# A change to a kernel

A Trainium2 kernel in Tile for eight cores. Each change is traced through the code before it is run; then its result is given, and at the end why.

## The inputs

From the reference program:

~~~python
D_MODEL = 1024
BATCH = 1
SEQ = 512
DEPTH = 1
CHUNK = 64
HEAD_DIM = 64
H_SB = 8
H_CH = 8
W_SB = H_SB * HEAD_DIM
W_CH = H_CH * HEAD_DIM
MIX_WIDTH = W_SB + W_CH
LOOKBACK = 8
BAND = (LOOKBACK + 1) * CHUNK
REL_CLIP = 128
Q_BLOCK = 128
D_FF = 2816
PLE_DIM = 256
EPS = 1e-6
NEG_INF = -1e30
kernel_name = "hybrid_stickbreak_chunkattn_macaron_block"
_drawn_inputs = setup_float32
def setup_float32(seed: int = 0) -> dict:
    key = jax.random.key(0)
    ks = jax.random.split(key, 24)
    f32 = jnp.float32
    def w(k, shape, fan_in):
        return jax.random.normal(k, shape, f32) * (fan_in ** -0.5)
    def gain(k, n):
        return 1.0 + 0.05 * jax.random.normal(k, (DEPTH, n), f32)
    return {
        "x": jax.random.normal(ks[0], (BATCH, SEQ, D_MODEL), f32),
        "p": jax.random.normal(ks[1], (DEPTH, BATCH, SEQ, PLE_DIM), f32),
        "g_ffn1_pre": gain(ks[2], D_MODEL),
        "g_ffn1_post": gain(ks[3], D_MODEL),
        "w_ffn1_gate": w(ks[4], (DEPTH, D_MODEL, D_FF), D_MODEL),
        "w_ffn1_up": w(ks[5], (DEPTH, D_MODEL, D_FF), D_MODEL),
        "w_ffn1_down": w(ks[6], (DEPTH, D_FF, D_MODEL), D_FF),
        "g_mix_pre": gain(ks[7], D_MODEL),
        "g_mix_post": gain(ks[8], D_MODEL),
        "w_in": w(ks[9], (DEPTH, D_MODEL, 3 * MIX_WIDTH), D_MODEL),
        "g_out_sb": gain(ks[10], W_SB),
        "g_out_ch": gain(ks[11], W_CH),
        "rel_bias": 0.02 * jax.random.normal(ks[12], (DEPTH, H_CH, 2 * REL_CLIP + 1), f32),
        "w_out": w(ks[13], (DEPTH, MIX_WIDTH, D_MODEL), MIX_WIDTH),
        "g_ffn2_pre": gain(ks[14], D_MODEL),
        "g_ffn2_post": gain(ks[15], D_MODEL),
        "w_ffn2_gate": w(ks[16], (DEPTH, D_MODEL, D_FF), D_MODEL),
        "w_ffn2_up": w(ks[17], (DEPTH, D_MODEL, D_FF), D_MODEL),
        "w_ffn2_down": w(ks[18], (DEPTH, D_FF, D_MODEL), D_FF),
        "w_ple_proj": w(ks[19], (DEPTH, PLE_DIM, D_MODEL), PLE_DIM),
        "w_ple_gate": w(ks[20], (DEPTH, D_MODEL, D_MODEL), D_MODEL),
        "g_ple_post": gain(ks[21], D_MODEL),
    }
def setup_float32(seed=0):
    import zlib
    import numpy as np
    out = dict(_drawn_inputs(seed))
    spreads = {}
    factors = {'rel_bias': 8.0, 'g_ffn2_pre': 2.837, 'g_ffn2_post': 4.064, 'g_ple_post': 2.999}
    for name, (base, spread) in spreads.items():
        noise = np.random.default_rng([zlib.crc32(name.encode()), seed]).standard_normal(out[name].shape)
        drawn = base * np.exp(spread * noise) if base else spread * noise
        out[name] = __import__('jax').numpy.asarray(drawn.astype(out[name].dtype))
    for name, factor in factors.items():
        out[name] = (out[name] * factor).astype(out[name].dtype)
    return out
def setup_inputs():
    return {k: jnp.asarray(v).astype(jnp.bfloat16) for k, v in setup_float32(0).items()}
~~~

## The kernel

This version passes the check below.

~~~python
import numpy as np
import ml_dtypes
import concourse.bass as bass
from concourse import mybir
BF = mybir.dt.bfloat16
F32 = mybir.dt.float32
A = mybir.ActivationFunctionType
OP = mybir.AluOpType
AX = mybir.AxisListType
ET = mybir.EngineType
ALL8 = ("core_a", "core_b", "hbm")
GROUPS = [list(range(8))]
EPS = 1e-6
NEG = -1e30
def input_shard_spec():
    return {
        "w_ffn1_gate": (None, None, ALL8),
        "w_ffn1_up": (None, None, ALL8),
        "w_ffn1_down": (None, ALL8, None),
        "w_ffn2_gate": (None, None, ALL8),
        "w_ffn2_up": (None, None, ALL8),
        "w_ffn2_down": (None, ALL8, None),
        "rel_bias": (None, ALL8, None),
    }
def _consts():
    p = np.arange(128)
    ident = (p[:, None] == p[None, :]).astype(np.float32)
    sel = np.zeros((128, 2, 32), np.float32)
    for m in range(2):
        for q in range(128):
            sel[q, m, m * 16 + q % 16] = 1.0
    negl = -(p[:, None] >= p[None, :]).astype(np.float32)
    negones = -np.ones((128, 128), np.float32)
    maskneg = np.where(p[:, None] >= p[None, :], NEG, 0.0).astype(np.float32)
    anti = ident[:, ::-1].copy()
    blk2 = (p[:, None] // 64 == np.arange(2)[None, :]).astype(np.float32) / 512.0
    late = np.concatenate([sel.reshape(128, 64), negl, negones, maskneg, anti, blk2], axis=1)
    quad = (p[:, None] % 32 == p[None, :] % 32).astype(np.float32) / 1024.0
    return ident.astype(ml_dtypes.bfloat16), late.astype(ml_dtypes.bfloat16), quad
def kernel(tc, ins, outs):
    nc = tc.nc
    early_np, late_np, quad_np = _consts()
    early_d = nc.inline_tensor(early_np, name="kearly")
    late_d = nc.inline_tensor(late_np, name="klate")
    quad_d = nc.inline_tensor(quad_np, name="kquad")
    brow_d = nc.dram_tensor("bias_row", [1, 640], BF, kind="Internal")
    x = ins["x"][0]
    PE = nc.tensor
    DV = nc.vector
    AC = nc.scalar
    GP = nc.gpsimd
    SP = nc.sync
    def mm(out, lhsT, rhs, start, stop, free=False):
        return PE.matmul(out, lhsT=lhsT, rhs=rhs, start=start, stop=stop, skip_group_check=free)
    with tc.sbuf_pool(name="sb", bufs=1) as sb, tc.sbuf_pool(name="wk", bufs=2) as wk, \
            tc.psum_pool(name="ps", bufs=8) as ps, \
            tc.manual_schedule(engines={ET.PE, ET.Activation, ET.DVE, ET.Pool}):
        def bank(shape=(128, 512), dt=F32):
            return ps.tile(list(shape), dt, name="bank", tag="bank")
        def gate_on(dma, inst):
            tc.add_manual_dep(
                dma.ins, inst.ins.name,
                mybir.DependencyInfo(mybir.DependencyClass.Sync, mybir.DependencyReason.DATA),
                reason="weights after",
            )
        recv = {f: [sb.tile([128, 1024], BF, name=f"recv{f}{m}") for m in range(4)] for f in (1, 2)}
        ua = {f: [[sb.tile([128, 8, 4, 32], BF, name=f"ua{f}{T}{kh}") for kh in range(2)] for T in range(2)] for f in (1, 2)}
        oa = [sb.tile([128, 8, 32], BF, name=f"oa{T}") for T in range(2)]
        og_ = [sb.tile([128, 8, 256], BF, name=f"oall{T}") for T in range(2)]
        shared = [t[:] for f in (1, 2) for t in recv[f]] + [t[:] for f in (1, 2) for l in ua[f] for t in l]
        shared += [t[:] for t in oa] + [t[:] for t in og_]
        dz = sb.tile([128, 512], BF, name="dz")
        DV.memset(dz[:], 0.0)
        tiny = sb.tile([1, 2], F32, name="tiny")
        DV.memset(tiny[:], 0.0)
        mhalf = sb.tile([128, 2], F32, name="mhalf")
        DV.memset(mhalf[:], -0.5)
        brow = sb.tile([1, 640], BF, name="brow")
        DV.memset(brow[:], 0.0)
        def warm(n):
            b = bank()
            for _ in range(n):
                mm(b[:], dz[:, 0:128], dz[:], True, True)
        def table(func):
            AC.activation(tiny[:, 1:2], tiny[:, 0:1], func)
        xt = [sb.tile([128, 1024], BF, name=f"xt{j}") for j in range(4)]
        xperm = x.rearrange("(H s m a) d -> H m s a d", H=2, s=8, m=2, a=16)
        w1g = sb.tile([128, 8, 352], BF, name="w1g")
        w1u = sb.tile([128, 8, 352], BF, name="w1u")
        gv = ins["w_ffn1_gate"][0].rearrange("(k p) f -> p k f", p=128)
        uv = ins["w_ffn1_up"][0].rearrange("(k p) f -> p k f", p=128)
        early = sb.tile([128, 128], BF, name="early")
        late = sb.tile([128, 578], BF, name="late")
        gst = sb.tile([8, 128], BF, name="gst")
        gst2 = sb.tile([24, 128], BF, name="gst2")
        def grow(q, dst, n, w):
            return q.dma_start(out=dst, in_=ins[n][0].rearrange("(k p) -> k p", p=w))
        SP.dma_start(out=xt[0][:], in_=xperm[0, 0])
        AC.dma_start(out=early[:], in_=early_d[:, :])
        grow(GP, gst[:], "g_ffn1_pre", 128)
        SP.dma_start(out=xt[1][:], in_=xperm[0, 1])
        table(A.Silu)
        AC.dma_start(out=w1g[:, 0:4, :], in_=gv[:, 0:4, :])
        SP.dma_start(out=w1u[:, 0:4, :], in_=uv[:, 0:4, :])
        for j in (2, 3):
            SP.dma_start(out=xt[j][:], in_=xperm[1, j - 2])
        SP.dma_start(out=w1g[:, 4:8, :], in_=gv[:, 4:8, :])
        SP.dma_start(out=w1u[:, 4:8, :], in_=uv[:, 4:8, :])
        ident = early[:, 0:128]
        sel = late[:, 0:64].rearrange("p (m t) -> p m t", m=2)
        negl = late[:, 64:192]
        negones = late[:, 192:320]
        maskneg = late[:, 320:448]
        anti = late[:, 448:576]
        blk2 = late[:, 576:578]
        wd = {f: sb.tile([128, 3, 1024], BF, name=f"w{f}d") for f in (1, 2)}
        def load_down(f, after=None):
            w = ins[f"w_ffn{f}_down"][0]
            ds = [SP.dma_start(out=wd[f][:, 0:2, :], in_=w[0:256, :].rearrange("(k p) d -> p k d", p=128)),
                  SP.dma_start(out=wd[f][0:96, 2, :], in_=w[256:352, :])]
            if after is not None:
                for d in ds:
                    gate_on(d, after)
        load_down(1)
        SP.dma_start(out=late[:], in_=late_d[:, :])
        quad = sb.tile([128, 128], F32, name="quad")
        SP.dma_start(out=quad[:], in_=quad_d[:, :])
        gpost = {}
        def load_gpost(n):
            t = sb.tile([128, 256], BF, name=n)
            g = ins[n][0]
            for q in range(4):
                SP.dma_start(out=t[32 * q:32 * q + 32, :],
                             in_=bass.AP(g.tensor, g.offset + 256 * q, [[0, 32], [1, 256]]))
            gpost[n] = t
        pid = SP.partition_id()
        xo = [sb.tile([128, 256], BF, name=f"xo{T}") for T in range(2)]
        for T in range(2):
            if T == 1:
                load_gpost("g_ffn1_post")
            for q in range(4):
                SP.dma_start(out=xo[T][32 * q:32 * q + 32, :], in_=x[bass.ds(pid * 32 + 256 * T, 32), 256 * q:256 * q + 256])
        for i, n in enumerate(("g_mix_pre", "g_ffn2_pre")):
            grow(SP, gst2[8 * i:8 * i + 8, :], n, 128)
        grow(SP, gst2[16:24, 0:64], "g_out_sb", 64)
        grow(SP, gst2[16:24, 64:128], "g_out_ch", 64)
        rbrow = sb.tile([1, 257], BF, name="rbrow")
        SP.dma_start(out=rbrow[:], in_=ins["rel_bias"][0])
        win = sb.tile([128, 8, 6, 64], BF, name="win")
        wiv = ins["w_in"][0].rearrange("(k p) (b c) -> p k b c", p=128, b=6)
        for b, dst in enumerate((0, 2, 4, 1, 3, 5)):
            SP.dma_start(out=win[:, :, dst, :], in_=wiv[:, :, b, bass.ds(pid * 64, 64)])
        winf = win[:].rearrange("p k b d -> p k (b d)")
        for n in ("g_mix_post", "g_ffn2_post", "g_ple_post"):
            load_gpost(n)
        ptok = sb.tile([64, 256], BF, name="ptok")
        for T in range(2):
            SP.dma_start(out=ptok[32 * T:32 * T + 32, :], in_=ins["p"][0, 0][bass.ds(pid * 32 + 256 * T, 32), :])
        wo = sb.tile([128, 8, 1024], BF, name="wo")
        wov = ins["w_out"][0].rearrange("(h r d) n -> h d r n", h=2, r=8)
        def load_wo(rh, after):
            for h in range(2):
                gate_on(SP.dma_start(out=wo[64 * h:64 * h + 64, 4 * rh:4 * rh + 4, :], in_=wov[h, :, 4 * rh:4 * rh + 4, :]), after)
        gT = sb.tile([128, 32], F32, name="gT")
        xT = sb.tile([128, 8, 512], BF, name="xT")
        warm(9)
        gps = bank((128, 8), BF)
        PE.transpose(gps[:], gst[:], ident[0:8, 0:8])
        def rs_pow(e, name, n=1):
            r = wk.tile([128, n], F32, name=name)
            GP.tensor_tensor(r[:], e, mhalf[:, 0:n], OP.pow)
            return r
        def stat_tile(j):
            sa = wk.tile([128, 1], F32, name=f"xsa{j}")
            sc = wk.tile([128, 1], F32, name=f"xsc{j}")
            ja = wk.tile([128, 512], BF, name="xja")
            jc = wk.tile([128, 512], BF, name="xjc")
            AC.activation(ja[:], xt[j][:, 0:512], A.Square, accum_out=sa[:])
            DV.scalar_tensor_tensor(jc[:], xt[j][:, 512:1024], 1.0, xt[j][:, 512:1024], OP.mult, OP.mult, accum_out=sc[:])
            e = wk.tile([128, 1], F32, name=f"xe{j}")
            DV.tensor_scalar(e[:], sa[:], sc[:], 1024 * EPS, OP.add, OP.add)
            return rs_pow(e[:], f"xr{j}")
        def diag_tile(j, r):
            dg = wk.tile([128, 128], BF, name=f"xdg{j}")
            DV.tensor_scalar(dg[:], ident, r[:], 32.0, OP.mult, OP.mult)
            return dg
        def turn_tile(j, dg):
            dst = xT[:, :, 128 * j:128 * j + 128]
            for hh in range(2):
                tp = bank((128, 4, 128))
                for k in range(4):
                    kk = 4 * hh + k
                    mm(tp[:, k, :], xt[j][:, 128 * kk:128 * kk + 128], dg[:], True, True)
                if hh == 0:
                    DV.tensor_tensor(dst[:, 0:4, :], tp[:], gT[:, 0:4].unsqueeze(2).to_broadcast([128, 4, 128]), OP.mult)
                else:
                    for k in range(4):
                        AC.activation(dst[:, 4 + k, :], tp[:, k, :], A.Copy, scale=gT[:, 4 + k:5 + k])
        rs = [stat_tile(j) for j in range(2)]
        dgs = [diag_tile(j, rs[j]) for j in range(2)]
        DV.tensor_copy(gT[:, 0:8], gps[:])
        for j in range(2):
            turn_tile(j, dgs[j])
        rs += [stat_tile(j) for j in (2, 3)]
        dgs += [diag_tile(j, rs[j]) for j in (2, 3)]
        MT = ((0, 128), (128, 128), (256, 96))
        hid = {f: sb.tile([128, 3, 512], BF, name=f"hid{f}", tag="hid") for f in (1, 2)}
        part = [sb.tile([128, 1024], BF, name=f"part{m}", tag=f"part{m}") for m in range(4)]
        gate = {}
        with tc.collective(replica_groups=GROUPS, shared_outs=shared, sems=24) as cc:
            sems = iter(cc.sems)
            def send(dst, src, **pat):
                s = next(sems)
                inc = cc.remote_dma_broadcast_einops(dst, src, remote_sem=s, **pat)
                return s, inc
            def land(token, dst):
                cc.wait_inc(token[0], token[1], acquire=[dst])
            def ffn_up(f, T, rhs_of, wg, wu, mid=None):
                bs = [bank() for _ in MT]
                for k in range(8):
                    for m, (c0, cn) in enumerate(MT):
                        for g, w in enumerate((wg, wu)):
                            i = mm(bs[m][0:cn, 256 * g:256 * g + 256], w[:, k, c0:c0 + cn], rhs_of(k),
                                   k == 0 and g == 0, k == 7, free=True)
                            gate.setdefault((f, T, k), i)
                    for fn in (mid or {}).get(k, ()):
                        fn()
                h = hid[f]
                for m, (c0, cn) in enumerate(MT):
                    s = wk.tile([128, 256], BF, name="silu")
                    AC.activation(s[0:cn, :], bs[m][0:cn, 0:256], A.Silu)
                    dst, a, b = h[0:cn, m, 256 * T:256 * T + 256], s[0:cn, :], bs[m][0:cn, 256:512]
                    if f == 2:
                        dst = dst.rearrange("p (mm s a) -> p s mm a", mm=2, s=8)
                        a, b = (z.rearrange("p (s mm a) -> p s mm a", mm=2, s=8) for z in (a, b))
                    DV.tensor_tensor(dst, a, b, OP.mult)
            def ffn_down(f, m, split):
                for h in range(2):
                    b = bank()
                    for k, (c0, cn) in enumerate(MT):
                        i = mm(b[:], hid[f][0:cn, k, 128 * m:128 * m + 128], wd[f][0:cn, k, 512 * h:512 * h + 512], k == 0, k == 2)
                        gate.setdefault((f, "down", m), i)
                    c = slice(512 * h, 512 * h + 512)
                    if h == 0:
                        DV.tensor_copy(part[m][:, c], b[:])
                    else:
                        AC.activation(part[m][:, c], b[:], A.Copy)
                    if split or h == 1:
                        c = c if split else slice(0, 1024)
                        land(send(recv[f][m][:, c], part[m][:, c], rearrange="R (S a) c -> S (R a) c"), recv[f][m][:, c])
            def sumsq(src, name, scale=1.0, out=None):
                s = out if out is not None else wk.tile([128, 1], F32, name=name)[:]
                junk = wk.tile([128, 256], BF, name="rjunk")
                AC.activation(junk[:], src, A.Square, scale=scale, accum_out=s)
                return s
            def fold(f, T, cb):
                for j in range(2):
                    for q in range(4):
                        mm(cb[32 * q:32 * q + 32, 0:256], sel[:, j, :], recv[f][2 * T + j][:, 256 * q:256 * q + 256],
                           j == 0, j == 1, free=True)
            def chain(T, src, cb, gp, resid, nm, weight, ssx, hold, first=None):
                if first is not None:
                    first()
                st = wk.tile([128, 3], F32, name="st3")
                if ssx is not None:
                    DV.tensor_scalar(st[:, 2:3], ssx, 256 * EPS, None, OP.add)
                ss = sumsq(src, "rss", 1.0 / weight)
                t = wk.tile([128, 256], F32, name="pn_t")
                DV.tensor_tensor(t[:], src, gp[:], OP.mult)
                yield
                rb = cb[:, 256:257]
                mm(rb, quad[:], ss, True, True, free=True)
                e = wk.tile([128, 1], F32, name="ne")
                DV.tensor_scalar(e[:], rb, EPS / weight ** 2, None, OP.add)
                r = rs_pow(e[:], "nr")
                h = sb.tile([128, 256], BF, name=f"{nm}{T}")
                hold["h"] = h
                if ssx is None:
                    DV.scalar_tensor_tensor(h[:], t[:], r[:], resid, OP.mult, OP.add)
                    return
                sumsq(t[:], "", out=st[:, 0:1])
                r2 = wk.tile([128, 1], F32, name="r2")
                DV.reciprocal(r2[:], e[:])
                junk2 = wk.tile([128, 256], BF, name="rjunk3")
                DV.scalar_tensor_tensor(junk2[:], t[:], 2.0, resid, OP.mult, OP.mult, accum_out=st[:, 1:2])
                yield
                sbk = cb[:, 260:263]
                mm(sbk, quad[:], st[:], True, True, free=True)
                s3 = wk.tile([128, 3], F32, name="s3")
                DV.tensor_copy(s3[:], sbk)
                d3 = wk.tile([128, 1], F32, name="d3")
                DV.tensor_scalar(d3[:], s3[:, 0:1], r2[:], s3[:, 2:3], OP.mult, OP.add)
                q = wk.tile([128, 1], F32, name="q2")
                DV.tensor_scalar(q[:], s3[:, 1:2], r[:], d3[:], OP.mult, OP.add)
                rr = rs_pow(q[:], "nr2")
                DV.scalar_tensor_tensor(h[:], t[:], r[:], resid, OP.mult, OP.add)
                d = wk.tile([128, 128], BF, name="diag")
                DV.tensor_scalar(d[:], ident, rr[:], None, OP.mult)
                hold["d"] = d
                yield
            def turn_h(h, d, cb):
                for j in range(2):
                    mm(cb[:, 256 + 128 * j:384 + 128 * j], h[:, 128 * j:128 * j + 128], d, True, True, free=True)
                return cb[:, 256:512].rearrange("p (j q t) -> p q j t", j=2, q=4)
            def gather(f, T, hold, cb, g0):
                pT = turn_h(hold["h"], hold["d"][:], cb)
                u = sb.tile([128, 4, 2, 32], BF, name=f"u{f}{T}")
                g = gT[:, g0:g0 + 8].rearrange("p (q j) -> p q j", q=4).unsqueeze(3)
                for kh in range(2):
                    qs = slice(2 * kh, 2 * kh + 2)
                    DV.tensor_tensor(u[:, qs], pT[:, qs], g[:, qs].to_broadcast([128, 2, 2, 32]), OP.mult)
                    land(send(ua[f][T][kh][:].rearrange("p r k t -> p r (k t)"),
                              u[:, qs].rearrange("p q j t -> p (q j t)"), repeat="R p f -> S p R f"), ua[f][T][kh][:])
            def hsq(h, name):
                s = sb.tile([128, 1], F32, name=name)
                return sumsq(h[:], "", out=s[:])
            qT = sb.tile([128, 512], BF, name="qT")
            kT = sb.tile([128, 512], BF, name="kT")
            v = sb.tile([128, 4, 128], BF, name="v")
            def qkv(T):
                qb, kv = bank((128, 256)), bank()
                for kh in range(2):
                    for k in range(4 * kh, 4 * kh + 4):
                        rhs = ua[1][T][kh][:, :, k % 4, :]
                        i = mm(qb[:], winf[:, k, 0:128], rhs, k == 0, k == 7)
                        gate.setdefault(("qkv", T, kh), i)
                        mm(kv[:, 0:256], winf[:, k, 128:256], rhs, k == 0, k == 7, free=True)
                    if kh == 1:
                        yield
                    for k in range(4 * kh, 4 * kh + 4):
                        for r in range(8):
                            p0 = 32 * (r % 4)
                            c0 = 256 + 128 * (r // 4)
                            mm(kv[p0:p0 + 32, c0:c0 + 128], ua[1][T][kh][:, r, k % 4, :], winf[:, k, 256:384],
                               False, k == 7, free=True)
                    if kh == 0:
                        yield
                c = slice(256 * T, 256 * T + 256)
                AC.activation(qT[:, c], qb[:], A.Copy, scale=0.125)
                DV.tensor_copy(kT[:, c], kv[:, 0:256])
                DV.tensor_copy(v[:, 2 * T:2 * T + 2, :].rearrange("p a b -> p (a b)"), kv[:, 256:512])
            btile = sb.tile([128, 512], BF, name="btile")
            def attention(T, S):
                nkt = 2 * T + 2
                qlo, qhi = 256 * T, 256 * T + 256
                zb = [bank() for _ in range(T + 1)]
                off = {}
                for kt in range(nkt):
                    off[kt] = (kt // 2, 256 * (kt % 2))
                q0 = {kt: max(qlo, 128 * kt) for kt in range(nkt)}
                def zreg(kt, a=None):
                    b, o = off[kt]
                    a = q0[kt] if a is None else a
                    return zb[b][:, o + a - q0[kt]:o + qhi - q0[kt]]
                def sreg(t, kt, a=None, b=None):
                    o = 512 * off[kt][0] + off[kt][1]
                    a = q0[kt] if a is None else a
                    b = qhi if b is None else b
                    return t[:, o + a - q0[kt]:o + b - q0[kt]]
                qts = (2 * T + 1, 2 * T)
                if T == 0:
                    cbk = bank()
                    creg = {1: cbk[:, 0:256], 0: cbk[:, 256:384]}
                else:
                    creg = {qt: bank()[:, 0:128 * qt + 128] for qt in qts}
                sbz = list(reversed(range(nkt)))
                chz = list(qts)
                for i in range(max(len(sbz), len(chz))):
                    if i < len(sbz):
                        kt = sbz[i]
                        mm(zreg(kt), kT[0:64, 128 * kt:128 * kt + 128], qT[0:64, q0[kt]:qhi],
                           kt % 2 == 1, False, free=True)
                    if i < len(chz):
                        qt = chz[i]
                        mm(creg[qt], qT[64:128, 128 * qt:128 * qt + 128], kT[64:128, 0:128 * qt + 128],
                           T == 1 or qt == 1, False, free=True)
                for kt in (2 * T + 1, 2 * T):
                    a = zreg(kt)[:, 0:128]
                    mm(a, ident, maskneg, False, True, free=True)
                for qt in qts:
                    mm(creg[qt], anti, btile[:, 128 * (3 - qt):512], False, True, free=True)
                yield
                sp = sb.tile([128, 512 * (T + 1)], BF, name=f"sp{T}")
                for b in reversed(range(T + 1)):
                    w = 384 if b == T else 512
                    AC.activation(sp[:, 512 * b:512 * b + w], zb[b][:, 0:w], A.Softplus)
                nmax = {}
                for qt in qts:
                    n = wk.tile([128, 1], F32, name=f"nmax{qt}")
                    DV.tensor_reduce(n[:], creg[qt], AX.X, OP.max, negate=True)
                    nmax[qt] = n
                yield
                for kt in reversed(range(nkt)):
                    mm(zreg(kt), negl, sreg(sp, kt), False, True, free=True)
                    for kp in range(kt + 1, nkt):
                        mm(zreg(kt, q0[kp]), negones, sreg(sp, kp), False, True, free=True)
                yield
                P = {qt: sb.tile([128, 128 * qt + 128], BF, name=f"P{qt}") for qt in qts}
                es = {}
                for qt in qts:
                    s = wk.tile([128, 1], F32, name=f"esum{qt}")
                    AC.activation(P[qt][:], creg[qt], A.Exp, bias=nmax[qt][:], accum_out=s[:])
                    es[qt] = s
                at = sb.tile([128, 512 * (T + 1)], BF, name=f"at{T}")
                for b in range(T + 1):
                    w = 384 if b == T else 512
                    AC.activation(at[:, 512 * b:512 * b + w], zb[b][:, 0:w], A.Exp)
                dg = {}
                for qt in qts:
                    ri = wk.tile([128, 1], F32, name=f"erec{qt}")
                    DV.reciprocal(ri[:], es[qt][:])
                    dg[qt] = wk.tile([128, 128], BF, name=f"edg{qt}")
                    DV.tensor_scalar(dg[qt][:], ident, ri[:], None, OP.mult)
                yield
                ptT = {}
                for qt in qts:
                    pb = bank()
                    w = 128 * qt + 128
                    for kt in range(qt + 1):
                        mm(pb[:, 128 * kt:128 * kt + 128], P[qt][:, 128 * kt:128 * kt + 128], dg[qt][:], True, True, free=True)
                    ptT[qt] = sb.tile([128, w], BF, name=f"ptT{qt}")
                    DV.tensor_copy(ptT[qt][:], pb[:, 0:w])
                yield
                ob = bank((128, 256))
                for i, kt in enumerate(range(nkt)):
                    mm(ob[0:64, q0[kt] - qlo:256], v[:, kt, 0:64], sreg(at, kt), kt == 0, kt == nkt - 1, free=True)
                n = 0
                for qt in qts:
                    for kt in range(qt + 1):
                        c = 128 * qt - qlo
                        mm(ob[64:128, c:c + 128], v[:, kt, 64:128], ptT[qt][:, 128 * kt:128 * kt + 128], n == 0, kt == qt, free=True)
                        n += 1
                osb = sb.tile([128, 256], BF, name=f"osb{T}")
                DV.tensor_copy(osb[:], ob[:])
                land(send(oa[T][:], osb[:].rearrange("p (s t) -> p s t", s=8), rearrange="R p S t -> S p R t"), oa[T][:])
            def w_out(T, hold):
                sq = sb.tile([128, 8, 32], BF, name=f"osq{T}")
                AC.activation(sq[:], oa[T][:], A.Square)
                og = sb.tile([128, 8, 32], BF, name=f"og{T}")
                DV.tensor_tensor(og[:], oa[T][:], gT[:, 24:32].unsqueeze(2).to_broadcast([128, 8, 32]), OP.mult)
                ssr = sb.tile([128, 32], BF, name=f"ssr{T}")
                with nc.allow_low_precision("eight squares, averaged over 512"):
                    DV.tensor_reduce(ssr[:], sq[:].rearrange("p r t -> p t r"), AX.X, OP.add)
                cb = bank()
                Fs = (cb, bank())
                for r in range(8):
                    for q in range(4):
                        for e in range(2):
                            mm(Fs[e][32 * q:32 * q + 32, 0:256], og[64 * e:64 * e + 64, r, :],
                               wo[64 * e:64 * e + 64, r, 256 * q:256 * q + 256], r == 0, r == 7, free=True)
                    if r == 3:
                        for q in range(4):
                            mm(cb[32 * q:32 * q + 32, 256:258], ssr[:], blk2, False, True, free=True)
                e2 = wk.tile([128, 2], F32, name="one")
                DV.tensor_scalar(e2[:], cb[:, 256:258], EPS, None, OP.add)
                ors = rs_pow(e2[:], "onr", n=2)
                fb = wk.tile([128, 256], F32, name="fb")
                AC.activation(fb[:], Fs[1][:, 0:256], A.Copy, scale=ors[:, 1:2])
                f2 = wk.tile([128, 256], F32, name="f2")
                DV.scalar_tensor_tensor(f2[:], cb[:, 0:256], ors[:, 0:1], fb[:], OP.mult, OP.add)
                hold["f"], hold["cb"] = f2, cb
            H1 = [{}, {}]
            H2 = [{}, {}]
            H3 = [{}, {}]
            S = {}
            def adv(g):
                return lambda: next(g, None)
            xss = [None, None]
            def chain1(T):
                cb = bank()
                H1[T]["cb"] = cb
                return chain(T, cb[:, 0:256], cb, gpost["g_ffn1_post"], xo[T][:], "h1", 0.5, xss[T], H1[T],
                             first=lambda: fold(1, T, cb))
            def late_chain(make):
                box = []
                def step():
                    if not box:
                        box.append(make())
                    next(box[0], None)
                return step
            ffn_up(1, 0, lambda k: xT[:, k, 0:256], w1g, w1u,
                   {4: [lambda: turn_tile(2, dgs[2])], 5: [lambda: turn_tile(3, dgs[3])]})
            for m in (0, 1):
                ffn_down(1, m, False)
            gps2 = bank((128, 24), BF)
            PE.transpose(gps2[:], gst2[:], ident[0:24, 0:24])
            DV.tensor_copy(gT[:, 8:32], gps2[:])
            DV.tensor_scalar(brow[:, 0:384], brow[:, 0:384], rbrow[:, 256:257], None, OP.add)
            rv = rbrow[:, 1:256]
            DV.tensor_copy(brow[:, 384:639], bass.AP(rv.tensor, rv.offset + 254, [rv.ap[0], [-1, 255]]))
            for T in range(2):
                xss[T] = hsq(xo[T], f"xoss{T}")
            SP.dma_start(out=brow_d[:, :], in_=brow[:])
            SP.dma_start(out=btile[:], in_=bass.AP(brow_d, 0, [[1, 128], [1, 512]]))
            c1A = late_chain(lambda: chain1(0))
            ffn_up(1, 1, lambda k: xT[:, k, 256:512], w1g, w1u,
                   {3: [c1A], 4: [c1A], 5: [c1A], 7: [lambda: gather(1, 0, H1[0], H1[0]["cb"], 8)]})
            load_wo(0, gate[(1, 1, 0)])
            for m in (2, 3):
                ffn_down(1, m, m == 3)
            table(A.Softplus)
            DV.memset(btile[64:128, 448:512], NEG)
            qkvA = qkv(0)
            next(qkvA)
            next(qkvA)
            c1B = late_chain(lambda: chain1(1))
            next(qkvA, None)
            c1B()
            load_wo(1, gate[("qkv", 0, 0)])
            attA = attention(0, S)
            next(attA)
            c1B()
            next(attA)
            c1B()
            next(attA)
            gather(1, 1, H1[1], H1[1]["cb"], 8)
            next(attA)
            next(attA)
            next(attA, None)
            h1ss = [hsq(H1[T]["h"], f"h1ss{T}") for T in range(2)]
            table(A.Softplus)
            qkvB = qkv(1)
            next(qkvB)
            next(qkvB)
            next(qkvB, None)
            w2g = sb.tile([128, 8, 352], BF, name="w2g")
            w2u = sb.tile([128, 8, 352], BF, name="w2u")
            gate_on(SP.dma_start(out=w2g[:], in_=ins["w_ffn2_gate"][0].rearrange("(k p) f -> p k f", p=128)), gate[("qkv", 1, 0)])
            gate_on(SP.dma_start(out=w2u[:], in_=ins["w_ffn2_up"][0].rearrange("(k p) f -> p k f", p=128)), gate[("qkv", 1, 0)])
            w_out(0, H2[0])
            def chain2(T):
                return chain(T, H2[T]["f"][:], H2[T]["cb"], gpost["g_mix_post"], H1[T]["h"][:], "h2", 1.0, h1ss[T], H2[T])
            c2A = chain2(0)
            attB = attention(1, S)
            next(attB)
            next(c2A)
            next(attB)
            next(c2A)
            next(attB)
            next(c2A)
            gather(2, 0, H2[0], H2[0]["cb"], 16)
            next(attB)
            def wout_B():
                w_out(1, H2[1])
                S["c2B"] = chain2(1)
                next(S["c2B"])
            table(A.Silu)
            ffn_up(2, 0, lambda k: ua[2][0][k // 4][:, :, k % 4, :], w2g, w2u,
                   {0: [adv(attB)], 1: [adv(attB)], 4: [wout_B], 5: [lambda: next(S["c2B"])], 6: [lambda: next(S["c2B"])],
                    7: [lambda: gather(2, 1, H2[1], H2[1]["cb"], 16)]})
            load_down(2, gate[(2, 0, 0)])
            for m in (0, 1):
                ffn_down(2, m, False)
            wp = sb.tile([128, 2, 1024], BF, name="wp")
            wg = sb.tile([128, 8, 1024], BF, name="wg")
            gate_on(SP.dma_start(out=wp[:], in_=ins["w_ple_proj"][0].rearrange("(k p) n -> p k n", p=128)), gate[(2, 0, 4)])
            def load_wg(h, after):
                gate_on(SP.dma_start(
                    out=wg[:, 4 * h:4 * h + 4, :],
                    in_=ins["w_ple_gate"][0, 512 * h:512 * h + 512, :].rearrange("(k p) n -> p k n", p=128)), after)
            load_wg(0, gate[(2, "down", 0)])
            ppT = bank((128, 2, 64), BF)
            for k in range(2):
                PE.transpose(ppT[:, k, :], ptok[:, 128 * k:128 * k + 128], ident[0:64, 0:64])
            pTs = sb.tile([128, 2, 64], BF, name="pTs")
            DV.tensor_copy(pTs[:], ppT[:])
            proj = sb.tile([128, 512], F32, name="proj")
            def ple_proj():
                pb = bank()
                for T in range(2):
                    for k in range(2):
                        for q in range(4):
                            mm(pb[32 * q:32 * q + 32, 256 * T:256 * T + 256], pTs[:, k, 32 * T:32 * T + 32],
                               wp[:, k, 256 * q:256 * q + 256], T == 0 and k == 0, k == 1, free=True)
                AC.activation(proj[:], pb[:], A.Copy)
            def chain3(T):
                cb = bank()
                H3[T]["cb"] = cb
                return chain(T, cb[:, 0:256], cb, gpost["g_ffn2_post"], H2[T]["h"][:], "h3", 0.5, None, H3[T],
                             first=lambda: fold(2, T, cb))
            def ple(T):
                cb = H3[T]["cb"]
                h3 = H3[T]["h"]
                pT = turn_h(h3, ident, cb)
                h3T = sb.tile([128, 8, 32], BF, name=f"h3T{T}")
                DV.tensor_copy(h3T[:].rearrange("p (q j) t -> p q j t", q=4), pT)
                yield
                gt = bank((128, 256))
                for k in range(8):
                    for q in range(4):
                        mm(gt[32 * q:32 * q + 32, :], h3T[:, k, :], wg[:, k, 256 * q:256 * q + 256], k == 0, k == 7, free=True)
                th = wk.tile([128, 256], F32, name="th")
                AC.activation(th[:], gt[:], A.Tanh, scale=0.5)
                e = wk.tile([128, 256], F32, name="e")
                DV.scalar_tensor_tensor(e[:], th[:], 1.0, proj[:, 256 * T:256 * T + 256], OP.add, OP.mult)
                ss = sumsq(e[:], "ess")
                t = wk.tile([128, 256], F32, name="et")
                DV.tensor_tensor(t[:], e[:], gpost["g_ple_post"][:], OP.mult)
                yield
                rb = cb[:, 256:257]
                mm(rb, quad[:], ss, True, True, free=True)
                ee = wk.tile([128, 1], F32, name="ne")
                DV.tensor_scalar(ee[:], rb, 4 * EPS, None, OP.add)
                r = rs_pow(ee[:], "nr")
                o = sb.tile([128, 256], BF, name=f"o{T}")
                DV.scalar_tensor_tensor(o[:], t[:], r[:], h3[:], OP.mult, OP.add)
                ov = outs[0][0, 256 * T:256 * T + 256, :].rearrange("(r t) (q c) -> q t r c", r=8, q=4)
                for qq in range(2):
                    p = slice(64 * qq, 64 * qq + 64)
                    land(send(og_[T][p], o[p, :], repeat="R p f -> S p R f"), og_[T][p])
                for q in range(4):
                    eng = AC if T == 1 and q % 2 else SP
                    eng.dma_start(out=ov[q], in_=og_[T][32 * q:32 * q + 32])
            c3A = late_chain(lambda: chain3(0))
            pA = late_chain(lambda: ple(0))
            ffn_up(2, 1, lambda k: ua[2][1][k // 4][:, :, k % 4, :], w2g, w2u,
                   {1: [ple_proj], 3: [c3A], 4: [c3A], 6: [pA]})
            load_wg(1, gate[(2, 1, 0)])
            ffn_down(2, 2, False)
            pA()
            ffn_down(2, 3, True)
            pA()
            c3B = late_chain(lambda: chain3(1))
            pB = late_chain(lambda: ple(1))
            c3B()
            c3B()
            warm(3)
            pB()
            pB()
            pB()
~~~

## The check

Each version is built for the chip and then run in the instruction-level simulator with its race detector on. The run must end, and the outputs must be finite and agree with the reference within bounds. A version can fail by a data race, a semaphore race, a deadlock, NaN or inf, wrong values, a read of memory that it has not written, or a refusal by the build. The simulator fills memory that was never written with NaN and refuses most reads of bytes that still belong to an earlier tile. Tile gives a tile its slot at its first write; tiles of one tag take their slots in the order in which the code first writes them, while other ready work may be reordered; a deadlock over slots is found when the kernel is built.

## Change 1, to the kernel above

~~~diff
--- before.py
+++ after.py
@@ -34,7 +34,8 @@
     maskneg = np.where(p[:, None] >= p[None, :], NEG, 0.0).astype(np.float32)
     anti = ident[:, ::-1].copy()
     blk2 = (p[:, None] // 64 == np.arange(2)[None, :]).astype(np.float32) / 512.0
-    late = np.concatenate([sel.reshape(128, 64), negl, negones, maskneg, anti, blk2], axis=1)
+    onehot = (p[:, None] == p[None, :] // 32).astype(np.float32)
+    late = np.concatenate([sel.reshape(128, 64), negl, negones, maskneg, anti, blk2, onehot], axis=1)
     quad = (p[:, None] % 32 == p[None, :] % 32).astype(np.float32) / 1024.0
     return ident.astype(ml_dtypes.bfloat16), late.astype(ml_dtypes.bfloat16), quad
 def kernel(tc, ins, outs):
@@ -85,12 +86,12 @@
             AC.activation(tiny[:, 1:2], tiny[:, 0:1], func)
         xt = [sb.tile([128, 1024], BF, name=f"xt{j}") for j in range(4)]
         xperm = x.rearrange("(H s m a) d -> H m s a d", H=2, s=8, m=2, a=16)
-        w1g = sb.tile([128, 8, 352], BF, name="w1g")
-        w1u = sb.tile([128, 8, 352], BF, name="w1u")
+        w1g = sb.tile([128, 8, 352], BF, name="w1g", tag="wgate")
+        w1u = sb.tile([128, 8, 352], BF, name="w1u", tag="wup")
         gv = ins["w_ffn1_gate"][0].rearrange("(k p) f -> p k f", p=128)
         uv = ins["w_ffn1_up"][0].rearrange("(k p) f -> p k f", p=128)
         early = sb.tile([128, 128], BF, name="early")
-        late = sb.tile([128, 578], BF, name="late")
+        late = sb.tile([128, 706], BF, name="late")
         gst = sb.tile([8, 128], BF, name="gst")
         gst2 = sb.tile([24, 128], BF, name="gst2")
         def grow(q, dst, n, w):
@@ -113,6 +114,7 @@
         maskneg = late[:, 320:448]
         anti = late[:, 448:576]
         blk2 = late[:, 576:578]
+        onehot = late[0:4, 578:706]
         wd = {f: sb.tile([128, 3, 1024], BF, name=f"w{f}d") for f in (1, 2)}
         def load_down(f, after=None):
             w = ins[f"w_ffn{f}_down"][0]
@@ -126,33 +128,28 @@
         quad = sb.tile([128, 128], F32, name="quad")
         SP.dma_start(out=quad[:], in_=quad_d[:, :])
         gpost = {}
-        def load_gpost(n):
-            t = sb.tile([128, 256], BF, name=n)
-            g = ins[n][0]
-            for q in range(4):
-                SP.dma_start(out=t[32 * q:32 * q + 32, :],
-                             in_=bass.AP(g.tensor, g.offset + 256 * q, [[0, 32], [1, 256]]))
-            gpost[n] = t
         pid = SP.partition_id()
+        xrow = sb.tile([64, 1024], BF, name="xrow")
+        for T in range(2):
+            SP.dma_start(out=xrow[32 * T:32 * T + 32, :], in_=x[bass.ds(pid * 32 + 256 * T, 32), :])
+        GPOST = ("g_ffn1_post", "g_mix_post", "g_ffn2_post", "g_ple_post")
+        grow4 = sb.tile([4, 4, 256], BF, name="grow4")
+        for i, n in enumerate(GPOST):
+            SP.dma_start(out=grow4[:, i, :], in_=ins[n][0].rearrange("(q c) -> q c", q=4))
         xo = [sb.tile([128, 256], BF, name=f"xo{T}") for T in range(2)]
-        for T in range(2):
-            if T == 1:
-                load_gpost("g_ffn1_post")
-            for q in range(4):
-                SP.dma_start(out=xo[T][32 * q:32 * q + 32, :], in_=x[bass.ds(pid * 32 + 256 * T, 32), 256 * q:256 * q + 256])
+        gp4 = sb.tile([128, 4, 256], BF, name="gp4")
+        gpost = {n: gp4[:, i, :] for i, n in enumerate(GPOST)}
+        win = sb.tile([128, 8, 6, 64], BF, name="win")
+        wiv = ins["w_in"][0].rearrange("(k p) (b c) -> p k b c", p=128, b=6)
+        for b, dst in enumerate((0, 2, 4, 1, 3, 5)):
+            SP.dma_start(out=win[:, :, dst, :], in_=wiv[:, :, b, bass.ds(pid * 64, 64)])
         for i, n in enumerate(("g_mix_pre", "g_ffn2_pre")):
             grow(SP, gst2[8 * i:8 * i + 8, :], n, 128)
         grow(SP, gst2[16:24, 0:64], "g_out_sb", 64)
         grow(SP, gst2[16:24, 64:128], "g_out_ch", 64)
         rbrow = sb.tile([1, 257], BF, name="rbrow")
         SP.dma_start(out=rbrow[:], in_=ins["rel_bias"][0])
-        win = sb.tile([128, 8, 6, 64], BF, name="win")
-        wiv = ins["w_in"][0].rearrange("(k p) (b c) -> p k b c", p=128, b=6)
-        for b, dst in enumerate((0, 2, 4, 1, 3, 5)):
-            SP.dma_start(out=win[:, :, dst, :], in_=wiv[:, :, b, bass.ds(pid * 64, 64)])
         winf = win[:].rearrange("p k b d -> p k (b d)")
-        for n in ("g_mix_post", "g_ffn2_post", "g_ple_post"):
-            load_gpost(n)
         ptok = sb.tile([64, 256], BF, name="ptok")
         for T in range(2):
             SP.dma_start(out=ptok[32 * T:32 * T + 32, :], in_=ins["p"][0, 0][bass.ds(pid * 32 + 256 * T, 32), :])
@@ -234,7 +231,7 @@
                         dst = dst.rearrange("p (mm s a) -> p s mm a", mm=2, s=8)
                         a, b = (z.rearrange("p (s mm a) -> p s mm a", mm=2, s=8) for z in (a, b))
                     DV.tensor_tensor(dst, a, b, OP.mult)
-            def ffn_down(f, m, split):
+            def ffn_down(f, m, split, mid=None):
                 for h in range(2):
                     b = bank()
                     for k, (c0, cn) in enumerate(MT):
@@ -245,6 +242,8 @@
                         DV.tensor_copy(part[m][:, c], b[:])
                     else:
                         AC.activation(part[m][:, c], b[:], A.Copy)
+                    for fn in (mid or {}).get(h, ()):
+                        fn()
                     if split or h == 1:
                         c = c if split else slice(0, 1024)
                         land(send(recv[f][m][:, c], part[m][:, c], rearrange="R (S a) c -> S (R a) c"), recv[f][m][:, c])
@@ -266,7 +265,7 @@
                     DV.tensor_scalar(st[:, 2:3], ssx, 256 * EPS, None, OP.add)
                 ss = sumsq(src, "rss", 1.0 / weight)
                 t = wk.tile([128, 256], F32, name="pn_t")
-                DV.tensor_tensor(t[:], src, gp[:], OP.mult)
+                DV.tensor_tensor(t[:], src, gp, OP.mult)
                 yield
                 rb = cb[:, 256:257]
                 mm(rb, quad[:], ss, True, True, free=True)
@@ -446,8 +445,9 @@
                 for r in range(8):
                     for q in range(4):
                         for e in range(2):
-                            mm(Fs[e][32 * q:32 * q + 32, 0:256], og[64 * e:64 * e + 64, r, :],
+                            i = mm(Fs[e][32 * q:32 * q + 32, 0:256], og[64 * e:64 * e + 64, r, :],
                                wo[64 * e:64 * e + 64, r, 256 * q:256 * q + 256], r == 0, r == 7, free=True)
+                    gate.setdefault(f"wo{T}", i)
                     if r == 3:
                         for q in range(4):
                             mm(cb[32 * q:32 * q + 32, 256:258], ssr[:], blk2, False, True, free=True)
@@ -488,28 +488,38 @@
             DV.tensor_scalar(brow[:, 0:384], brow[:, 0:384], rbrow[:, 256:257], None, OP.add)
             rv = rbrow[:, 1:256]
             DV.tensor_copy(brow[:, 384:639], bass.AP(rv.tensor, rv.offset + 254, [rv.ap[0], [-1, 255]]))
+            xb = bank()
+            for T in range(2):
+                for q in range(4):
+                    mm(xb[32 * q:32 * q + 32, 256 * T:256 * T + 256], ident[32 * T:32 * T + 32, 32 * T:32 * T + 32],
+                       xrow[32 * T:32 * T + 32, 256 * q:256 * q + 256], True, True, free=True)
+            for T in range(2):
+                AC.activation(xo[T][:], xb[:, 256 * T:256 * T + 256], A.Copy)
+            for i in range(2):
+                gb = bank()
+                mm(gb[:], onehot, grow4[:, 2 * i:2 * i + 2, :].rearrange("p a b -> p (a b)"), True, True)
+                DV.tensor_copy(gp4[:, 2 * i:2 * i + 2, :].rearrange("p a b -> p (a b)"), gb[:])
             for T in range(2):
                 xss[T] = hsq(xo[T], f"xoss{T}")
             SP.dma_start(out=brow_d[:, :], in_=brow[:])
             SP.dma_start(out=btile[:], in_=bass.AP(brow_d, 0, [[1, 128], [1, 512]]))
             c1A = late_chain(lambda: chain1(0))
-            ffn_up(1, 1, lambda k: xT[:, k, 256:512], w1g, w1u,
-                   {3: [c1A], 4: [c1A], 5: [c1A], 7: [lambda: gather(1, 0, H1[0], H1[0]["cb"], 8)]})
+            ffn_up(1, 1, lambda k: xT[:, k, 256:512], w1g, w1u, {3: [c1A], 4: [c1A], 6: [c1A]})
             load_wo(0, gate[(1, 1, 0)])
-            for m in (2, 3):
-                ffn_down(1, m, m == 3)
+            ffn_down(1, 2, False, {1: [lambda: gather(1, 0, H1[0], H1[0]["cb"], 8)]})
+            ffn_down(1, 3, True)
             table(A.Softplus)
             DV.memset(btile[64:128, 448:512], NEG)
             qkvA = qkv(0)
             next(qkvA)
             next(qkvA)
             c1B = late_chain(lambda: chain1(1))
+            c1B()
             next(qkvA, None)
-            c1B()
             load_wo(1, gate[("qkv", 0, 0)])
             attA = attention(0, S)
+            c1B()
             next(attA)
-            c1B()
             next(attA)
             c1B()
             next(attA)
@@ -522,43 +532,44 @@
             qkvB = qkv(1)
             next(qkvB)
             next(qkvB)
+            w_out(0, H2[0])
             next(qkvB, None)
-            w2g = sb.tile([128, 8, 352], BF, name="w2g")
-            w2u = sb.tile([128, 8, 352], BF, name="w2u")
+            w2g = sb.tile([128, 8, 352], BF, name="w2g", tag="wgate")
+            w2u = sb.tile([128, 8, 352], BF, name="w2u", tag="wup")
             gate_on(SP.dma_start(out=w2g[:], in_=ins["w_ffn2_gate"][0].rearrange("(k p) f -> p k f", p=128)), gate[("qkv", 1, 0)])
             gate_on(SP.dma_start(out=w2u[:], in_=ins["w_ffn2_up"][0].rearrange("(k p) f -> p k f", p=128)), gate[("qkv", 1, 0)])
-            w_out(0, H2[0])
             def chain2(T):
                 return chain(T, H2[T]["f"][:], H2[T]["cb"], gpost["g_mix_post"], H1[T]["h"][:], "h2", 1.0, h1ss[T], H2[T])
             c2A = chain2(0)
             attB = attention(1, S)
+            next(c2A)
             next(attB)
             next(c2A)
             next(attB)
             next(c2A)
             next(attB)
-            next(c2A)
             gather(2, 0, H2[0], H2[0]["cb"], 16)
             next(attB)
+            next(attB)
+            table(A.Silu)
             def wout_B():
                 w_out(1, H2[1])
                 S["c2B"] = chain2(1)
                 next(S["c2B"])
-            table(A.Silu)
+            def step2B():
+                next(S["c2B"])
             ffn_up(2, 0, lambda k: ua[2][0][k // 4][:, :, k % 4, :], w2g, w2u,
-                   {0: [adv(attB)], 1: [adv(attB)], 4: [wout_B], 5: [lambda: next(S["c2B"])], 6: [lambda: next(S["c2B"])],
-                    7: [lambda: gather(2, 1, H2[1], H2[1]["cb"], 16)]})
+                   {0: [adv(attB)], 3: [wout_B], 5: [step2B], 6: [step2B]})
             load_down(2, gate[(2, 0, 0)])
-            for m in (0, 1):
-                ffn_down(2, m, False)
+            ffn_down(2, 0, False)
+            ffn_down(2, 1, False, {0: [lambda: gather(2, 1, H2[1], H2[1]["cb"], 16)]})
             wp = sb.tile([128, 2, 1024], BF, name="wp")
             wg = sb.tile([128, 8, 1024], BF, name="wg")
-            gate_on(SP.dma_start(out=wp[:], in_=ins["w_ple_proj"][0].rearrange("(k p) n -> p k n", p=128)), gate[(2, 0, 4)])
-            def load_wg(h, after):
+            gate_on(SP.dma_start(out=wp[:], in_=ins["w_ple_proj"][0].rearrange("(k p) n -> p k n", p=128)), gate["wo1"])
+            for h in range(4):
                 gate_on(SP.dma_start(
-                    out=wg[:, 4 * h:4 * h + 4, :],
-                    in_=ins["w_ple_gate"][0, 512 * h:512 * h + 512, :].rearrange("(k p) n -> p k n", p=128)), after)
-            load_wg(0, gate[(2, "down", 0)])
+                    out=wg[:, 2 * h:2 * h + 2, :],
+                    in_=ins["w_ple_gate"][0, 256 * h:256 * h + 256, :].rearrange("(k p) n -> p k n", p=128)), gate["wo1"])
             ppT = bank((128, 2, 64), BF)
             for k in range(2):
                 PE.transpose(ppT[:, k, :], ptok[:, 128 * k:128 * k + 128], ident[0:64, 0:64])
@@ -595,7 +606,7 @@
                 DV.scalar_tensor_tensor(e[:], th[:], 1.0, proj[:, 256 * T:256 * T + 256], OP.add, OP.mult)
                 ss = sumsq(e[:], "ess")
                 t = wk.tile([128, 256], F32, name="et")
-                DV.tensor_tensor(t[:], e[:], gpost["g_ple_post"][:], OP.mult)
+                DV.tensor_tensor(t[:], e[:], gpost["g_ple_post"], OP.mult)
                 yield
                 rb = cb[:, 256:257]
                 mm(rb, quad[:], ss, True, True, free=True)
@@ -614,12 +625,9 @@
             c3A = late_chain(lambda: chain3(0))
             pA = late_chain(lambda: ple(0))
             ffn_up(2, 1, lambda k: ua[2][1][k // 4][:, :, k % 4, :], w2g, w2u,
-                   {1: [ple_proj], 3: [c3A], 4: [c3A], 6: [pA]})
-            load_wg(1, gate[(2, 1, 0)])
-            ffn_down(2, 2, False)
-            pA()
-            ffn_down(2, 3, True)
-            pA()
+                   {1: [ple_proj], 4: [c3A], 5: [c3A], 7: [pA]})
+            ffn_down(2, 2, False, {0: [pA]})
+            ffn_down(2, 3, True, {0: [pA]})
             c3B = late_chain(lambda: chain3(1))
             pB = late_chain(lambda: ple(1))
             c3B()
~~~

### Trace

1. The hunks, in order:
 - `_consts`: `onehot` appended to `late`, width 578 to 706.
 - Tags `wgate`/`wup` on `w1g`, `w1u` (later `w2g`, `w2u`).
 - `onehot = late[0:4, 578:706]`.
 - `load_gpost` and the DMAs into `xo` removed. `xrow`, `grow4`, `gp4` added; `win` loads moved ahead.
 - `ffn_down` gets `mid`.
 - `gp[:]` becomes `gp`.
 - `w_out` records `gate["wo{T}"]`.
 - New PE block: bank `xb` to `xo`, two banks `gb` to `gp4`.
 - The steps of `c1A`, `c1B`, `c2A`, `c2B`, `attB`, `c3A`, `pA`, the gathers and `w_out(0)` are reordered.
 - `wp`/`wg` loads gated on `gate["wo1"]`, `wg` in four pieces.

2. Constant width: 64 + 4·128 + 2 = 578, plus 128 = 706. `onehot[p, c]` is 1 where p = c//32, so rows 0..3 cover c = 0..127. `late[0:4, 578:706]` is [4, 128] and is loaded by the one `late` DMA.

3. Gains: `grow4[:, i, :]` takes [4, 256] from `rearrange("(q c) -> q c", q=4)`. `mm(gb[:], onehot, ...)` has K = 4, M = 128, N = 512, which is 2 KiB, one bank. Output row c equals row c//32 of `grow4`, the layout that `load_gpost` gave. i = 0 fills gains 0,1 and i = 1 fills 2,3; all four are written before the first `c1A`. Each `gb` has one matmul, so one row position per bank. The bf16 values pass through unchanged.

4. Shared tags: can `w2g` land on `w1g` while it is still read? Both are [128, 8, 352]. The last readers of `w1g` are in `ffn_up(1, 1, ...)`, ahead of `qkv(1)`. The `w2g` DMA is the first write of that tile, so Tile holds the slot until those reads release it. No earlier instruction needs `w2g`, so no cycle forms.

5. Semaphores: `sems=24`. Sends are 5 + 5 from `ffn_down`, 8 from four gathers, 2 from attention, 4 from `ple`, 24 in all. The moved gathers keep that count, and every core runs the same code, so the pairing is the same on all cores.

6. Generator counts. `chain` with `ssx` has three yields.
 - `c1A` runs at k = 3, 4, 6, then gather in `ffn_down(1, 2)`, so `hold["d"]` exists.
 - `c1B` runs before the last `next(qkvA, None)`, before the first `next(attA)`, and after the second; then gather.
 - `c2A` runs three times before its gather. `c2B` runs in `wout_B` and at k = 5 and 6.
 - `attB` has five yields: five plain nexts, then `adv` at k = 0 emits `ob` and its send, ahead of `wout_B` at k = 3, which reads `oa[1]`.
 - `c3A` runs twice, and `pA` at k = 7 and in two `ffn_down` mids, three in all.

 None raises StopIteration.

7. Could eight bank slots deadlock? In `ffn_up(2, 0)` there are three `bs`, then `ob`, then `cb` and the second `Fs` bank: 6. In `ffn_up(1, 1)`: three plus the chain's `cb`. In attention T = 1: two `zb`, two `creg`, one `cb` of `H2[0]`, and later a `pb` at a time: 6. Every release precedes the eighth further need.

8. Gates: `gate.setdefault(f"wo{T}", i)` is set in `w_out(1)`, called at k = 3 of `ffn_up(2, 0)`, before the `wp` and `wg` lines read `gate["wo1"]`. The four `wg` pieces cover k = 0..7.

9. The `xb` block: `mm(xb[32 * q:32 * q + 32, 256 * T:256 * T + 256], ident[32 * T:32 * T + 32, 32 * T:32 * T + 32], xrow[32 * T:32 * T + 32, ...], True, True, free=True)`.
 - Values: an identity block on 32 rows copies token t, columns 256q.., to partition 32q + t. That is the old `xo` layout.
 - `start=True` each time clears bits only, and nothing accumulates, so the flags lose no data.
 - Trips: T = 0, q = 0 has operands on partitions 0–31, so row tile 0, column tile 0, output partitions 0–31, columns 0–255 (bytes 0–1023). T = 0, q = 3: row tile 0, column tile 96. T = 1, q = 0: operands on partitions 32–63, row tile 32, column tile 0, output partitions 0–31, columns 256–511 (bytes 1024–2047). T = 1, q = 3: row tile 32, column tile 96.

10. Does anything keep T = 0 and T = 1 apart on one bank and quadrant? `xb` is a single [128, 512] fp32 tile, 2 KiB, one bank. T = 0, q and T = 1, q write the same quadrant from row tiles 0 and 32. The Trainium skill's PSUM page says that different row tiles cannot access one bank at the same time, that software must synchronise them, and that disjoint columns in one bank × quadrant still collide. The eight matmuls follow directly on PE, with no reader between them: the `AC.activation(xo[T][:], ...)` copies come after the loop.

11. Does queue order on PE close it? The Trainium skill's TensorE page says that matmuls on distinct row and column tiles run concurrently, starting about 4 ns apart, while one of 256 columns streams for about 107 ns or more. T = 1, q = 0 stands four places after T = 0, q = 0, and T = 0, q = 3 directly precedes it; these use disjoint parts of the array. Nothing occupies row tile 32 to hold T = 1 back. Program order therefore leaves the writes overlapping in time. Two PE instructions under Tile get queue order only, which does not cover different row tiles.

12. Compare other places with partial rows.
 - `w_out` sends row halves e = 0 and e = 1 to `Fs = (cb, bank())`, a bank per row tile; the K = 128 `blk2` matmuls into `cb` share rows with e = 0.
 - In attention, `kT[0:64]` products go to `zb` and `qT[64:128]` products to `creg`, separate banks. The later K = 128 matmuls into those banks overlap their rows.
 - `ffn_down` mixes K = 128 and K = 96, both from row 0.

 Only `xb` takes two disjoint row tiles into one bank.

13. The weighing: layouts, counts, gates, tags and slots all close. The `xb` block puts two row tiles on the same bank and quadrants with nothing to order them, and it is issued back to back on every schedule, before any chain reads `xo`. A race detector that covers PSUM bank conflicts should stop there. The remaining doubt is whether its model lets same-queue matmuls overlap across row tiles. The forecast is a PSUM bank conflict.

Verdict before the run: it fails with a data race (chance of passing: 20 in 100).

### Result

The version failed with a data race.

~~~text
concourse.bass_interp.WorkerRaceCondition: Worker process crashed during simulation: 1 (exit code 1), 2 (exit code 1), 3 (exit code 1), 4 (exit code 1), 5 (exit code 1), 6 (exit code 1), 7 (exit code 1), 8 (exit code 1)
Worker 1 raised bass_rust.PsumBankConflict: PSUM bank conflict (core 0): PE WRITE(bank_416) and the earlier PE WRITE(bank_416) both use PSUM bank 3, partitions 0-31, and nothing orders them: the earlier instruction is PE instruction #208 and engine PE is only synchronized with PE instructions through #180. PSUM collision: two Tensor Engine matmuls from different row tiles (stationary operands at SBUF partitions 0 and 32, tiling mode 32x32) write the same PSUM bank quadrant (partitions 0-31 and 0-31) without ordering. The PE array runs different row tiles of one tiling mode concurrently; on trn [cut]
Prior Instruction I-417 :  PE Matmult wait:S[DMAHW5_88]>=32 out=[dt.float32@bank_416_set:[[512, 32], [1, 256]]] in=[dt.bfloat16@xrow_163_set:[[1024, 32], [1, 256]], dt.bfloat16@early_139_set:[[128, 32], [1, 32]]] start_tensor_calc=True stop_tensor_calc=True tile_size=(32, 32) tile_position=(0, 0) ldweights=False  layer=timed_kernel
Current Instruction I-421 :  PE Matmult wait:S[DMAHW6_88]>=32 out=[dt.float32@bank_416_set+256:[[512, 32], [1, 256]]] in=[dt.bfloat16@xrow_163_set+32768:[[1024, 32], [1, 256]], dt.bfloat16@early_139_set+4128:[[128, 32], [1, 32]]] start_tensor_calc=True stop_tensor_calc=True tile_size=(32, 32) tile_position=(32, 0) ldweights=False  layer=timed_kernel
Prior Instruction Traceback:
File "kernel.py", line 494, in kernel
mm(xb[32 * q:32 * q + 32, 256 * T:256 * T + 256], ident[32 * T:32 * T + 32, 32 * T:32 * T + 32],
File "kernel.py", line 55, in mm
return PE.matmul(out, lhsT=lhsT, rhs=rhs, start=start, stop=stop, skip_group_check=free)
F
~~~

## Trying a fix

Steps 9 to 11 found it: I-417 and I-421 are the q = 0 matmuls of T = 0 and T = 1, both in bank_416, row tiles 0 and 32. The repair can give both one row tile; contracting all 64 rows of `xrow` does so without another bank.

~~~diff
--- before.py
+++ after.py
@@ -492,6 +492,6 @@
             for T in range(2):
                 for q in range(4):
-                    mm(xb[32 * q:32 * q + 32, 256 * T:256 * T + 256], ident[32 * T:32 * T + 32, 32 * T:32 * T + 32],
-                       xrow[32 * T:32 * T + 32, 256 * q:256 * q + 256], True, True, free=True)
+                    mm(xb[32 * q:32 * q + 32, 256 * T:256 * T + 256], ident[0:64, 32 * T:32 * T + 32],
+                       xrow[:, 256 * q:256 * q + 256], True, True, free=True)
             for T in range(2):
                 AC.activation(xo[T][:], xb[:, 256 * T:256 * T + 256], A.Copy)
~~~

All eight matmuls now use the row tile at partition 0 with K = 64, so queue order suffices. `ident[0:64, 32 * T:32 * T + 32]` selects row 32T + t and multiplies the other loaded, finite rows by zero, so the values of `xo` stay exact. No bank is added, and `w_out` already uses K = 64 with M = 32. The first fault may have hidden another in the reordered chains or sends; their counts close, so a pass is likely. Chance of passing: 86 in 100.

The patched version passed the check.

The run confirms that one row tile for all eight `xb` matmuls clears the report and that the outputs stay within bounds; the patched version was not run on a chip. The patch cures the fault. It keeps the rest of the change. The other printed matmuls show no further place to mend. No run tested the reordered steps alone.

## Why change 1 failed

The rule is in the message and in the Trainium skill's PSUM page: different row tiles of one tiling mode may not write one bank and quadrant at the same time, and software must order them. Before the change DMAs filled `xo`, so no matmul stood here.

A chip is at risk too: the same page measured error 1004 for such writes at four or more columns, and these have 256. This kernel on a chip: not run.

The trace in hindsight. Steps 9 to 11 decided it, and they hold. Steps 5 and 6 also hold on a recount.

The result settles the doubt in step 13: the checker does treat same-queue matmuls of different row tiles of one tiling mode that write the same PSUM bank and quadrant as unordered. Step 7's slot claim was loosely argued, but the patched version, which differs only in the operands of the `xb` matmul, passes, so the simulator found no fault in the other hunks.

To carry over. When a change adds matmuls that run on different row tiles of one tiling mode (operands at SBUF partitions 0 and 32 here) and whose outputs share one PSUM bank and quadrant, check for an ordering beyond the PE queue, even if their columns are disjoint.
